# A change to a kernel

A Trainium2 kernel in Tile. Each change is traced through the code before it is run; then its result is given, and at the end why.

## The inputs

From the reference program:

~~~python
D_MODEL = 1024
BATCH = 1
SEQ = 512
DEPTH = 1
CHUNK = 64
N_META = 16
HEAD_DIM = 64
D_RW = D_MODEL // 2
H_RW = D_RW // HEAD_DIM
D_FX = D_MODEL // 2
H_FX = D_FX // HEAD_DIM
LORA_W = 64
LORA_A = 64
LORA_G = 128
D_FF = 4 * D_MODEL
QBLK = 128
C_RW = 3 * D_RW + LORA_W + LORA_A + LORA_G
C_FX = 3 * D_FX + H_FX
C_GATE = 2 * D_MODEL
C_IN = C_RW + C_FX + C_GATE
NORM_EPS = 1e-6
GN_EPS = 64e-5
DECAY_OFFSET = 0.5
kernel_name = "rwkv7_fox_gated_hybrid_trunk"
_drawn_inputs = setup_inputs
def setup_inputs(seed: int = 0) -> dict:
    key = jax.random.key(seed)
    ks = jax.random.split(key, 26)
    nrm = lambda k, shape, s: jax.random.normal(k, shape, jnp.float32) * s
    L = DEPTH
    return {
        "x": nrm(ks[0], (BATCH, SEQ, D_MODEL), 1.0),
        "meta": nrm(ks[1], (N_META, D_MODEL), 1.0),
        "norm_mix": 1.0 + nrm(ks[2], (L, D_MODEL), 0.02),
        "w_in": nrm(ks[3], (L, D_MODEL, C_IN), D_MODEL ** -0.5),
        "b_gate": nrm(ks[4], (L, C_GATE), 0.1),
        "b_f": 1.0 + nrm(ks[5], (L, H_FX), 0.5),
        "tm_mu": jax.random.uniform(ks[6], (L, C_RW), jnp.float32),
        "w0": jax.random.uniform(ks[7], (L, D_RW), jnp.float32, -4.0, 1.0),
        "w_lora_up": nrm(ks[8], (L, LORA_W, D_RW), LORA_W ** -0.5),
        "a0": nrm(ks[9], (L, D_RW), 0.1),
        "a_lora_up": nrm(ks[10], (L, LORA_A, D_RW), LORA_A ** -0.5),
        "g_lora_up": nrm(ks[11], (L, LORA_G, D_RW), LORA_G ** -0.5),
        "k_k": 0.85 + nrm(ks[12], (L, D_RW), 0.05),
        "k_a": 1.0 + nrm(ks[13], (L, D_RW), 0.05),
        "r_k": nrm(ks[14], (L, H_RW, HEAD_DIM), 0.1),
        "lnx_g": 1.0 + nrm(ks[15], (L, D_RW), 0.02),
        "lnx_b": nrm(ks[16], (L, D_RW), 0.02),
        "q_gain": 1.0 + nrm(ks[17], (L, HEAD_DIM), 0.02),
        "k_gain": 1.0 + nrm(ks[18], (L, HEAD_DIM), 0.02),
        "w_out_rw": nrm(ks[19], (L, D_RW, D_MODEL), D_RW ** -0.5),
        "w_out_fx": nrm(ks[20], (L, D_FX, D_MODEL), D_FX ** -0.5),
        "w_o": nrm(ks[21], (L, D_MODEL, D_MODEL), D_MODEL ** -0.5),
        "norm_mlp": 1.0 + nrm(ks[22], (L, D_MODEL), 0.02),
        "w_up": nrm(ks[23], (L, D_MODEL, D_FF), D_MODEL ** -0.5),
        "w_down": nrm(ks[24], (L, D_FF, D_MODEL), D_FF ** -0.5),
    }
def setup_inputs(seed=0):
    import zlib
    import numpy as np
    out = dict(_drawn_inputs(seed))
    spreads = {}
    factors = {'norm_mix': 3.954,
     'b_gate': 3.612,
     'a0': 4.921,
     'k_k': 64.0,
     'k_a': 3.592,
     'lnx_g': 186.686,
     'lnx_b': 196.254,
     'q_gain': 38.164,
     'k_gain': 38.022,
     'norm_mlp': 12.945}
    for name, (base, spread) in spreads.items():
        noise = np.random.default_rng([zlib.crc32(name.encode()), seed]).standard_normal(out[name].shape)
        drawn = base * np.exp(spread * noise) if base else spread * noise
        out[name] = __import__('jax').numpy.asarray(drawn.astype(out[name].dtype))
    for name, factor in factors.items():
        out[name] = (out[name] * factor).astype(out[name].dtype)
    return out
~~~

## The kernel

This version passes the check below. Parts that the changes do not touch are left out, as marked.

~~~python
import bisect
import math
from contextlib import ExitStack, nullcontext
import concourse.bass as bass
import concourse.tile as tile
from concourse import mybir
from concourse._compat import with_exitstack
F32 = mybir.dt.float32
F32R = mybir.dt.float32r
BF16 = mybir.dt.bfloat16
I32 = mybir.dt.int32
AF = mybir.ActivationFunctionType
ALU = mybir.AluOpType
AX = mybir.AxisListType
PSUM = bass.MemoryType.PSUM
# ... lines 16 to 18 left out
S = 512
TP = 576
PADT = TP - T
NCH = 9
# ... lines 23 to 27 left out
SLOTS = ("L0", "L1", "bkT", "Bm")
# ... lines 29 to 47 left out
def bc(ap, dim, n):
    shape = list(ap.shape)
    shape.insert(dim, n)
    return ap.unsqueeze(dim).to_broadcast(shape)
class Clock:
# ... lines 53 to 67 left out
    def ready(self, *aps):
        return max([self.w.get(a.tensor.name, 0.0) for a in aps] + [0.0])
    def book(self, eng, at, cost):
        sp = self.spans.setdefault(eng, [])
        for j in range(max(bisect.bisect_left(sp, (at, at)) - 1, 0), len(sp)):
            if sp[j][0] - at >= cost or (self.urgent and sp[j][0] > at):
                break
            at = max(at, sp[j][1])
        bisect.insort(sp, (at, at + cost))
        return at
    def read(self):
        new = self.nc.cur_bb.bb.instructions[self.seen:]
        self.seen += len(new)
        for x in new:
            outs = [o.bass_ap for o in x.outs if hasattr(o, "bass_ap")]
            ins = [o.bass_ap for o in x.ins if hasattr(o, "bass_ap")]
            if not outs:
                continue
            for o in outs:
                t = o.tensor
                if hasattr(t, "cap_key") and t.name not in self.free:
                    ring, n = self.rings.setdefault(str(t.cap_key).rsplit("_", 2)[0], []), t.tag_meta.bufs
                    self.free[t.name] = self.last(ring[-n]) if len(ring) >= n else 0.0
                    ring.append(t.name)
            names = [a.tensor.name for a in ins]
            out = outs[0].tensor.name
            eng = "Pool" if out.startswith("wlo") else str(x.engine).split(".")[-1]
            def cols(a):
# ... lines 96 to 107 stand in the diff
                self.pe = end = max(self.pe, deps) + cost
            else:
                size = max([cols(a) for a in outs + (ins if "Reduce" in str(x.opcode) else [])])
                if eng in self.RATE and "DMA" not in str(x.opcode):
                    fixed, per = self.RATE[eng]
                    end = self.book(eng, max(deps, self.last(out)), fixed + per * size) + fixed + per * size
                else:
                    cost = 0.3 + size * 128 * 4 / 2.0e5
                    end = self.book("DMA", max(deps, self.last(out)), cost) + cost + 2.0
            for o in outs:
# ... lines 118 to 122 left out
class Turns:
# ... lines 124 to 130 left out
    def run(self):
        ck = self.clock
        while self.streams:
# ... lines 134 to 137 left out
            at = next((i for i, t in enumerate(times) if t + self.ROOM[self.streams[i][0]] <= ck.pe + ck.SLACK), None)
            if at is None:
                at = min(range(len(times)), key=lambda i: times[i])
                assert times[at] < math.inf, "no stream can go on"
                ck.pe = max(ck.pe, times[at])
            s = self.streams[at]
            ck.urgent = 0 <= s[0] < 2
            with self.tc.high_priority() if ck.urgent else nullcontext():
# ... lines 146 to 149 left out
            ck.read()
@with_exitstack
def kernel_body(ctx, tc, ht, x, win, par, cst, gain, lora, wout, wo, wup, wdn, out, dbg=None):
    nc = tc.nc
    dbg = dbg or {}
    mm = nc.tensor.matmul
    act = nc.scalar.activation
    V, G, A = nc.vector, nc.gpsimd, nc.scalar
    def dump(name, ap):
        if name in dbg:
            nc.sync.dma_start(dbg[name], ap)
# ... lines 161 to 167 stand in the diff
    pr1 = cp.tile([128, 14], F32, name="pr1")
    prh = cp.tile([128, 4, 4], F32, name="prh")
    qg8 = cp.tile([128, 1], F32, name="qg8")
    eps = cp.tile([128, 1], F32, name="eps")
    even = cp.tile([128, 2], F32, name="even")
    smask = cp.tile([128, NCH, 64], BF16, name="smask")
    def rsqrt(x, pool, tag, shape, iters=3):
        y = pool.tile(shape, F32, name=tag + "y", tag=tag + "y")
# ... lines 176 to 187 left out
    def load_h(src, low, tag, bufs):
        raw = wp.tile([128, 512], F32, name=tag + "raw", bufs=bufs[0])
        asked.append(nc.sync.dma_start(raw, src))
        hi = wp.tile([128, 512], F32R, name=tag + "hi", bufs=bufs[1])
        lo = wp.tile([128, 512], F32R, name=tag + "lo", bufs=bufs[2])
        casts.append((A.copy(hi, raw), low.tensor_tensor(lo, raw, hi.bitcast(F32), ALU.subtract)))
        return hi, lo
    def load_w(src, low=(V, V)):
        return [load_h(src[:, 512 * j:512 * j + 512], low[j], "w", (4, 4, 4)) for j in range(2)]
# ... lines 197 to 214 left out
    def split(hi, lo, x):
        return A.copy(hi, x), V.tensor_tensor(lo, x, hi.bitcast(F32), ALU.subtract)
    def passes(w, x):
        return ((w[0], x[0]), (w[0], x[1]), (w[1], x[0]))
    yp = ctx.enter_context(tc.tile_pool(name="yp", bufs=1))
    kp = ctx.enter_context(tc.tile_pool(name="kp", bufs=1))
# ... lines 221 to 224 left out
    with ExitStack() as st:
# ... lines 226 to 228 left out
        def psm(name="psm"):
            return ps.tile([128, 512], F32, name=name, tag="sm", bufs=4)
# ... lines 231 to 233 left out
        rp = st.enter_context(tc.tile_pool(name="rp", bufs=1))
        def tshift(blk, dst, tag="tm"):
            tm = rp.tile([128, 1 + T], F32, name="tm", tag=tag)
            V.memset(tm[:, 0:1], 0.0)
            def evac(po, sl):
                act(tm[:, sl.start + 1:sl.stop + 1], po, AF.Copy, scale=pr[:, C_MU + blk:C_MU + blk + 1])
                return V.scalar_tensor_tensor(dst[:, sl], po, pr1[:, blk:blk + 1], tm[:, sl], ALU.mult, ALU.add)
            return evac
        V.memset(eps, 1e-6)
        tiny = rp.tile([128, 1], F32, name="tiny")
        primed, last = {}, {}
        ck = Clock(nc)
# ... lines 246 to 248 left out
        fF = kp.tile([8, T], F32, name="fF", tag="Bm", bufs=2)
# ... lines 250 to 252 left out
        lfs = [rp.tile([128, TP], F32, name=f"lf{i}", tag=("okk", "orr")[i]) for i in range(2)]
        lf, gf = (x[:, :T] for x in lfs)
        with tc.tile_pool(name="xp", bufs=2) as xp:
            ones = xp.tile([128, 128], F32, name="ones", bufs=1)
            V.memset(ones, 1.0)
            xt = [yp.tile([128, KB, HT], F32, name=f"xt{t}", tag=("y_rw", "y_fx")[t]) for t in range(2)]
# ... lines 259 to 270 left out
            nc.sync.dma_start(cs, cst)
# ... lines 272 to 282 left out
            rss = [xp.tile([128, HT], F32, name="rs", bufs=2) for t in range(2)]
# ... lines 284 to 307 left out
            def products(t, c):
                for q, po in enumerate(pos[t]):
                    for k in range(2 * c, 2 * c + 2):
                        i = 2 * q + k // 4
                        for n, (a, b) in enumerate(passes((ohi[i], olo[i]), U)):
                            mm(po, a[:, 128 * (k % 4):128 * (k % 4) + 128], b[:, k, tks[t]], start=k + n == 0, stop=k == 7 and n == 2)
            ET = mybir.EngineType
            with tc.manual_schedule(engines={ET.PE, ET.Activation, ET.DVE, ET.Pool}):
                V.memset(wf, 0.0)
                V.tensor_tensor(wf[:, :, :8], pr[:, C_FL:].rearrange("p (a b) -> p a b", b=8), bc(pr[:, C_GN:C_GN + 8], 2, 8), ALU.mult)
                V.tensor_scalar(pr1, pr[:, C_MU:C_MU + 14], -1.0, 1.0, ALU.mult, ALU.add)
                warm = psm("warm")
                for i in range(8):
                    mm(warm[:, :128], ones, ones, start=True, stop=True)
                col = [[psm(name)[:, :HT] for name in ("pss", "pf")] for t in range(2)]
                pos = [[ppj(tag)[:, :HT] for tag in tags] for tags in (("pj", "pj"), ("ch", "py"))]
                for c in range(4):
                    square(0, c)
                    for k in range(2):
                        mm(col[0][0], ones, sqs[0, c][:, k, :], start=c + k == 0, stop=c + k == 4)
# ... lines 328 to 351 left out
                A.copy(part[0], col[1][0])
                products(0, 0)
                col[1][0] = psm("pss")[:, :HT]
                mm(col[1][0], ones, part[0], start=True, stop=True)
# ... lines 356 to 378 left out
                for c in range(4):
                    products(1, c)
                    if c < 2:
                        A.copy(part[1 + c], col[c][1])
# ... lines 383 to 389 left out
                V.tensor_reduce(pick, ident.rearrange("p (g a) -> p a g", g=4)[:, :8, :], AX.X, ALU.add)
                for t in range(2):
                    pf = psm("pf")[:8, :HT]
                    mm(pf, pick, part[1 + t], start=True, stop=True)
# ... lines 394 to 397 left out
        y_rw = yp.tile([128, 4, S], F32, name="y_rw")
# ... lines 399 to 402 left out
        V.tensor_scalar(prh[:, 3, :], pr[:, C_KA:C_KA + 4], -0.5, 1.0, ALU.mult, ALU.add)
        V.tensor_scalar(qg8, pr[:, C_QG:C_QG + 1], 0.125, None, ALU.mult)
        for qd in range(4):
            for odd in range(2):
                G.memset(even[32 * qd:32 * qd + 32, odd:odd + 1], float(qd % 2 == odd))
        G.memset(smask, 1.0)
        G.memset(smask[:, :, 0:1], 0.0)
        tanh(gf, gf, scale=0.5)
# ... lines 411 to 417 stand in the diff
        hss = [slice(0, 64), slice(64, 128)]
        def banks(n):
            return ck.ring("sm", n, 4)
        chains, lent = [0], []
        def block_bank():
            free = [(ck.ring("pj", 1, 2), 0, "pj")]
            if not chains[0]:
                free += [(ck.ring(tag, 1, 1), 1, tag) for tag in ("ch", "py")]
# ... lines 426 to 443 left out
        def convert(job, raws):
# ... lines 445 to 447 left out
            for raw in raws:
                hi = wp.tile([128, 512], F32R, name="whi", bufs=4)
                lo = wp.tile([128, 512], F32R, name="wlo", bufs=4)
                after(A.copy(hi, raw), last["ACT"])
# ... lines 452 to 454 left out
        def projections(total):
            fetched, done = None, 0
            while done < total:
# ... lines 458 to 462 left out
                while cur is not None:
# ... lines 464 to 469 left out
                    for a0, a1 in parts:
                        po = None
                        n = 0
                        for k in range(KB):
                            if k % 2 == 0 or a1 - a0 > 300:
                                yield lambda f=po is None: max(ck.ready(*w[k // 4]), block_bank()[0] if f else 0.0)
# ... lines 476 to 479 left out
                            for a, b in passes(wk(w, k), U):
                                mm(po, a, b[:, k, a0:a1], start=n == 0, stop=n == 23)
                                n += 1
                        evac(po, slice(a0, a1))
# ... lines 484 to 488 left out
        def gate_job(i):
            def begin():
                def evac(po, sl):
                    gt = fp.tile([128, S], F32, name="gt")
                    act(gt, po, AF.Identity, bias=pr[:, C_BG + i:C_BG + i + 1])
                    A.dma_start(gates_d[i], gt)
# ... lines 495 to 503 left out
        def divided():
            yield chained[1]
            for k in range(2):
                split(*two(0, k), y_rw[:, k, :])
# ... lines 508 to 511 left out
            for k in range(2, 4):
                split(*two(0, k), y_rw[:, k, :])
        forgot = Event()
        def forget():
# ... lines 516 to 518 left out
            after(act(f1, f1, AF.Exp, scale=-1.0), pin)
# ... lines 520 to 595 left out
        def attention():
            for p in range(4):
# ... lines 598 to 632 left out
                def turned(i, pes):
                    for e in range(2):
# ... lines 635 to 639 left out
                        pt = psm("ppt")
# ... lines 641 to 644 left out
                        pt = pt.rearrange("p (a b) -> p a b", b=128)
# ... lines 646 to 650 left out
                def mixed():
                    yield lambda: max(ck.ready(vt, vm, pTm, *pT), banks(1))
                    py = psm("py")
# ... lines 654 to 689 left out
        def load_lora(p, part, bufs):
            raw = lora_raws.pop((p, part))
            lw = [wp.tile([128, 128], F32R, name=f"lw{part}{i}", bufs=bufs) for i in range(2)]
            after(A.copy(lw[0], raw), last["ACT"])
# ... lines 694 to 697 left out
        class Pair:
            def __init__(self, p):
                self.p, self.b0 = p, B_PAIR + 6 * p + 3
            def col(self, base):
                return pr[:, base + self.p:base + self.p + 1]
            def ask_block(self, name, i, bufs=1, need=None):
                def begin():
                    t = rp.tile([128, TP], F32, name=name, bufs=bufs)
                    setattr(self, name, t)
                    return tshift(3 * self.p + i, pad(t))
                return ask(1, self.b0 + i, begin, need=need)
            def ask_keys(self, need=None):
                self.k_in = self.ask_block("okk", 0, need=need)
                self.r_in = self.ask_block("orr", 1, need=need)
            def ask_values(self, need=None):
                self.v_in = self.ask_block("ov", 2, 2, need=need)
            def decay(self):
                p = self.p
                lw = load_lora(p, 0, 1)
                self.sg = sg = rp.tile([128, TP], F32, name="sg")
                self.tha = rp.tile([128, TP], F32, name="tha")
                dst = [pad(sg), pad(self.tha)]
                for a0, a1 in ((0, HT), (HT, T)):
                    yield lambda: max(ck.ready(lhi, llo, *lw), banks(2))
                    pos = [psm("pup")[:, :HT] for i in range(2)]
                    for n, (wi, xi) in enumerate(((0, 0), (0, 1), (1, 0))):
                        for po, hs in zip(pos, hss):
                            mm(po, lw[wi][hs], (lhi, llo)[xi][hs, 0, a0:a1], start=n == 0, stop=n == 2)
                    for i in range(2):
                        tanh(dst[i][:, a0:a1], pos[i], bias=prh[:, i, p:p + 1], scale=0.5)
                V.tensor_scalar(dst[0], dst[0], 0.5, 0.5, ALU.mult, ALU.add)
                self.lc = lc = rp.tile([128, TP], F32, name="lc")
                V.tensor_tensor_scan(lc, smask.rearrange("p a b -> p (a b)"), sg, 0.0, ALU.mult, ALU.add)
                self.P = P = rp.tile([128, NCH, 64], F32, name="P")
                act(P.rearrange("p a b -> p (a b)"), lc, AF.Exp, scale=-CDEC)
                act(lc, lc, AF.Exp, scale=CDEC)
                self.pend = rp.tile([128, NCH], F32, name="pend", bufs=4)
                V.tensor_copy(self.pend, P[:, :, 63])
            def keys(self):
                p = self.p
                okr, thr, kp, pinv = self.okk[:, PADT:], self.tha[:, PADT:], self.sg, v9(self.lc)
                self.sq = sq = rp.tile([128, TP], F32, name="sq")
                s_ = act(sq[:, :T], okr, AF.Square, scale=self.col(C_KK))
                yield lambda: max(ck.ready(sq), banks(2))
                for hc in (slice(0, HT), slice(HT, T)):
                    pq = psm("pkk")[:, :HT]
                    mm(pq, ones_blk, sq[:, hc], start=True, stop=True)
# ... lines 745 to 747 left out
                act(sq[:, :T], sq[:, :T], AF.Exp, scale=-0.5)
# ... lines 749 to 752 left out
                self.BK = BK = rp.tile([128, NCH, 2, 64], F32, name="BK", tag="BK")
                self.KT = KT = rp.tile([128, NCH, 2, 64], F32, name="KT", tag="KT")
# ... lines 755 to 757 left out
                V.tensor_tensor(KT, BK, self.P[:, :, 63:64].unsqueeze(2).to_broadcast([128, NCH, 2, 64]), ALU.mult)
            def rows(self):
                kkn, r3, P = v9(self.okk), v9(self.orr), self.P
                self.L = l0, l1 = [kp.tile([128, NCH, 128], F32, name=f"L{e}", bufs=2) for e in range(2)]
                V.scalar_tensor_tensor(l0[:, :, 1:64], kkn[:, :, 1:64], -1.0, P[:, :, 0:63], ALU.mult, ALU.mult)
                V.tensor_scalar(l0[:, :, 0:1], kkn[:, :, 0:1], -1.0, None, ALU.mult)
                A.copy(l1[hss[1], :, :64], l0[hss[1], :, :64])
                V.tensor_tensor(l0[:, :, 64:128], r3, P, ALU.mult)
                A.copy(l1[hss[1], :, 64:], l0[hss[1], :, 64:])
                G.tensor_tensor(self.sq[:, :S], self.orr[:, 64:], self.sg[:, 64:], ALU.mult)
            def bonus(self):
                rkb = rp.tile([128, 128], F32, name="rkb", tag="yT")
                after(V.tensor_scalar(rkb, ones_blk, self.col(C_RK), None, ALU.mult), last["DVE"])
                yield lambda: max(ck.ready(rkb, self.sq), banks(1))
                bp = psm("pbn")
                mm(bp, rkb, self.sq[:, :S], start=True, stop=True)
                self.bv = bv = rp.tile([128, S], F32, name="bv", bufs=2)
                V.tensor_tensor(bv, bp, self.ov[:, 64:], ALU.mult)
                act(bv, bv, AF.Identity, bias=self.col(C_LB))
            def scores(self):
                BK, L, KT = self.BK, self.L, self.KT
                self.bkT = bkT = kp.tile([128, NCH, 128], F32, name="bkT", bufs=2)
                self.Bm = Bm = kp.tile([128, NCH, 128], F32, name="Bm", bufs=2)
                for c0 in range(0, NCH, 3):
                    yield lambda: max(ck.ready(BK, *L) if c0 == 0 else 0.0, banks(2))
                    sb, sk = [psm("psr").rearrange("p (a b) -> p a b", b=128) for e in range(2)]
                    for j in range(3):
                        for sp, row, turn in ((sb, 0, 1), (sk, 1, -1)):
                            for (e, hs), os in zip(enumerate(hss), hss[::turn]):
                                mm(sp[os, j, :], BK[hs, c0 + j, row, :], L[e][hs, c0 + j, :], start=True, stop=True)
                    V.tensor_tensor(Bm[:, c0:c0 + 3, :], sb[:, :3, :], bc(tmask, 1, 3), ALU.mult)
                    for e, os in enumerate(hss[::-1]):
                        V.tensor_tensor(L[e][os, c0:c0 + 3, :], sk[os, :3, :], bc(tmask[os], 1, 3), ALU.mult)
                    yield lambda: max(ck.ready(KT), banks(1))
                    pb = psm("pbt").rearrange("p (a b) -> p a b", b=128)
                    for c in range(c0, c0 + 3):
                        nc.tensor.transpose(pb[:, c - c0, :], KT[:, c, :, :].rearrange("p a b -> p (a b)"), ident)
                    A.copy(bkT[:, c0:c0 + 3, :64], pb[:, :3, :64])
                    for hs, os in zip(hss, hss[::-1]):
# ... lines 797 to 803 stand in the diff
            At, X = (AX_[i][:, :1024].rearrange("p (a b) -> p a b", b=32) for i in range(2))
# ... lines 805 to 811 stand in the diff
            def blocks16(i):
                two = AX_[i][:, :1056].rearrange("p (b x) -> p b x", b=2)[:, :, :512]
                return two.rearrange("p b (t i) -> p b t i", i=32)[:, :, :16, :16]
            At2, X2 = blocks16(0), blocks16(1)
            tmp = rp.tile([128, 256], F32, name="tmp", tag="yT")
            for s in range(15):
                m, w = 15 - s, s + 1
                t3 = tmp[:, :2 * m * w].rearrange("p (b t j) -> p b t j", b=2, j=w)
                V.tensor_tensor(t3, At2[:, :, s + 1:, s:s + 1].to_broadcast([128, 2, m, w]), bc(X2[:, :, s, :w], 2, m), ALU.mult)
                V.tensor_tensor(X2[:, :, s + 1:, :w], X2[:, :, s + 1:, :w], t3, ALU.add)
# ... lines 822 to 867 stand in the diff
            def ppy(name):
                return ps.tile([128, 512], F32, name=name, tag="py", bufs=1)
            def new_uv(c):
                uv = rp.tile([128, 2, 2, 2, 64], F32, name="uv", bufs=2)
                pv = ppy("pvt").rearrange("p (a b) -> p a b", b=128)
                for pr_ in range(2):
                    nc.tensor.transpose(pv[:64, pr_, :], prs[pr_].ov[:, 64 * c:64 * c + 64], ident)
                for e in range(2):
                    A.copy(uv[hss[1 - e], :, e, :, :], bc(pv[:64, :2, 64 * e:64 * e + 64], 1, 2))
                return uv
            yield lambda: math.inf if lent else max(ck.ready(Tt, prs[1].bkT), ck.ring("py", 1, 1))
            uv = new_uv(0)
            for e, hs in enumerate(hss):
                V.memset(uv[hs, 1, e, :, :], 0.0)
            for c in range(NCH):
                yield lambda: max(ck.ready(uv), ck.ring("ch", 1, 1) if c == 0 else 0.0)
# ... lines 884 to 896 stand in the diff
                    nxt = new_uv(c + 1)
                    if c == NCH - 2:
                        values_read[g].done = True
                        if g == 0:
                            seconds[0].ask_values()
                    SP = rp.tile([128, 2, 64], F32, name="SP")
                    for e, hs in enumerate(hss):
                        for pr_ in range(2):
                            act(SP[hs, pr_], uv[hs, 1, e, pr_], AF.Copy, scale=prs[pr_].pend[hs, c:c + 1])
                yield lambda: max(ck.ready(uv), ck.ring("py", 1, 1))
                if c < NCH - 1:
                    for pr_ in range(2):
                        for e, hs in enumerate(hss):
                            mm(ch[hs, 2, pr_, :], prs[pr_].bkT[:, c, 64 * e:64 * e + 64], uv[:, 0, e, pr_, :], start=True, stop=True)
                    for e, hs in enumerate(hss):
                        V.tensor_tensor(nxt[hs, 1, e], ch[hs, 2], SP[hs], ALU.add)
                if c > 0:
# ... lines 914 to 923 stand in the diff
                if c < NCH - 1:
                    uv = nxt
            chained[g].done = True
            chains[0] -= 1
        def group_norm(g, y, c0, prs, lws):
            st1 = rp.tile([128, 2, 4], F32, name="st1")
            V.tensor_reduce(st1, y, AX.X, ALU.add)
            V.tensor_scalar(st1, st1, 1.0 / 64, None, ALU.mult)
            V.tensor_tensor(y, y, bc(st1, 3, 64), ALU.subtract)
            ysq = rp.tile([128, 2, 4, 64], F32, name="ysq", tag="Ain")
            act(ysq, y, AF.Square)
            st2 = rp.tile([128, 2, 4], F32, name="st2")
# ... lines 936 to 948 stand in the diff
            for pr_ in range(2):
# ... lines 950 to 956 stand in the diff
            normalised[g][c0 // 4].done = True
        inverted = [Event() for g in range(2)]
        values_read = [Event() for g in range(2)]
        seconds = []
        chained = [Event() for g in range(2)]
        def recurrent():
            pairs = [Pair(p) for p in range(4)]
# ... lines 964 to 966 left out
            for g in range(2):
                prs = pairs[2 * g:2 * g + 2]
                for j, q in enumerate(prs):
# ... lines 970 to 972 left out
                    if j == 0:
                        prs[1].ask_keys(done)
                        prs[1].ask_values()
# ... lines 976 to 978 left out
                    q.rows()
# ... lines 980 to 983 left out
                    if j == 0:
                        yield from prs[1].decay()
# ... lines 986 to 991 left out
                yield from inverse(g, [q.Bm for q in prs], (lambda: pairs[2].ask_keys(inverted[0])) if g == 0 else lambda: None)
                inverted[g].done = True
                turns.add(0, chain(g, prs))
# ... lines 995 to 1007 left out
        dump("y_rw", y_rw.rearrange("p a b -> p (a b)"))
# ... lines 1009 to 1014 left out
    def ppd():
        tag = ("pj", "pj", "ch", "py")[wide[0] % 4]
        wide[0] += 1
        return ps.tile([128, 512], F32, name="pd", tag=tag, bufs=2 if tag == "pj" else 1)
    with ExitStack() as st:
# ... lines 1020 to 1024 left out
        for m in range(KB):
            w = ahead.pop() if ahead else load_w(wout[m])
            pp = []
            for br in range(2):
                g = mp.tile([128, S], F32, name=f"gl{br}", bufs=2)
                nc.sync.dma_start(g, gates_d[8 * br + m])
                act(g, g, AF.Tanh, scale=0.5)
                po = ppo()
                n = 0
                for k in range(4 * br, 4 * br + 4):
                    for a, b in passes(wk(w, k), (0, 1)):
                        mm(po, a, ys[k][:, b, :], start=n == 0, stop=n == 11)
# ... lines 1037 to 1040 left out
            merged = act(mhi[:, m, :], pp[0], AF.Copy, scale=0.5)
# ... lines 1042 to 1052 left out
        for j in range(2):
            we = yp.tile([128, 2, 2, 512], F32R, name=f"we{j}", tag=("y_rw", "y_fx")[j])
# ... lines 1055 to 1080 left out
        def turned(i, xt):
            tk = slice(128 * i, 128 * i + 128)
            for j in range(2):
                kk = slice(4 * j, 4 * j + 4)
                pt = ppd().rearrange("p (b c) -> p b c", c=128)
# ... lines 1086 to 1090 left out
        for i in range(4):
# ... lines 1092 to 1105 left out
            for j in range(2):
                cols = slice(512 * j, 512 * j + 512)
# ... lines 1108 to 1114 left out
    with ExitStack() as st:
# ... lines 1116 to 1141 left out
        B11, B12, B22, B21, T1, T2, T3, T4 = range(8)
# ... lines 1143 to 1145 left out
        ready = []
        sums = {}
# ... lines 1148 to 1181 left out
        for p0, n_pairs in zip(FIRST, SLICES):
# ... lines 1183 to 1191 left out
            for n, b_ in enumerate(blocks):
# ... lines 1193 to 1201 left out
                if n % 2 == 0:
                    R = yp.tile([128, 8, 256], F32, name="R", tag=("y_rw", "y_fx")[n // 2 % 2])
# ... lines 1204 to 1209 left out
            def product(x, left, start, stop, end=False):
                for j in range(n_pairs):
                    fill(1)
                    w = ready.pop(0)
# ... lines 1214 to 1222 left out
                    for i, k, u in order:
                        rows, cols = parts(x)[i]
                        for n, (a, c) in enumerate(passes((fhi, flo), u)):
                            mm(x[i][:, cols], a[:, k, left, 128 * rows:128 * rows + 128], c[:, cols], start=start and k == 0 and n == 0,
# ... lines 1227 to 1231 left out
            def gathered(v, left):
                for i, x in enumerate(own(left)):
                    if first:
                        A.copy(v[:, i], x)
                    else:
                        V.tensor_tensor(v[:, i], v[:, i], x, ALU.add)
            def add(a, b, i, x, op, cols=WHOLE):
                h = hr[a][b][:, i, cols]
                V.tensor_tensor(h, h, x[:, cols], op)
            def store(a, b, i, cols=WHOLE, queue=nc.sync):
                r0 = 256 * a + 128 * i
                queue.dma_start(out[r0:r0 + 128, 512 * b:512 * b + 512][:, cols], hr[a][b][:, i, cols])
            def added(a, b, left, op, end=False):
                xs = own(left, end)
                for n, (x, (i, cols)) in enumerate(zip(xs, parts(xs))):
                    add(a, b, i, x, op, cols)
                    if end:
                        store(a, b, i, cols, nc.scalar if n == 1 else nc.sync)
# ... lines 1250 to 1274 left out
def host_layout(x, meta, norm_mix, w_in, b_gate, b_f, tm_mu, w0, w_lora_up, a0, a_lora_up, g_lora_up, k_k, k_a, r_k,
                lnx_g, lnx_b, q_gain, k_gain, w_out_rw, w_out_fx, w_o, norm_mlp, w_up, w_down):
    import numpy as np
# ... lines 1278 to 1282 left out
    cols = [rw[:, 1536:]]
    for p in range(4):
        s = slice(128 * p, 128 * p + 128)
        cols += [fx[:, 512 * j:512 * j + 512][:, s] for j in (0, 1, 2)]
        cols += [rw[:, 512 * j:512 * j + 512][:, s] for j in (1, 0, 2)]
    win = blocks(np.concatenate(cols + [gt], axis=1))
# ... lines 1289 to 1296 left out
    par += [np.concatenate([q_gain[0]] * 2), np.concatenate([k_gain[0]] * 2)]
    par += list(b_gate[0].reshape(16, 128))
    bf = np.zeros(128, b_f.dtype)
    bf[:8] = b_f[0]
    par.append(bf)
    par += list(norm_mix[0].reshape(8, 128))
    par += list(fx[:, 1536:].reshape(8, 128, 8).transpose(0, 2, 1).reshape(64, 128))
    i = np.arange(128)
# ... lines 1305 to 1311 stand in the diff
        "ht": np.concatenate([meta, x[0]], axis=0).T.reshape(4, 2, 128, 2, HT).transpose(3, 0, 2, 1, 4).reshape(2, 4, 128, 2 * HT),
        "x": x[0],
        "win": win,
        "par": np.stack(par, axis=1),
        "cst": cst,
        "gain": norm_mlp,
        "lora": np.stack([np.concatenate([w_lora_up[0], a_lora_up[0]], axis=0), g_lora_up[0]], axis=1)
# ... lines 1319 to 1324 left out
def kernel(**inputs):
    import numpy as np
    import concourse.bacc as bacc
    from concourse.bass_utils import run_bass_kernel_spmd
    packed = host_layout(**{k: np.asarray(v) for k, v in inputs.items()})
    nc = bacc.Bacc("TRN2", target_bir_lowering=False, num_devices=1, dynamic_dma_scratch_size=1024)
    arrays, args = {}, []
    for name, a in packed.items():
        a = np.ascontiguousarray(a)
# ... lines 1334 to 1340 left out
~~~

## The check

Each version is built for the chip and then run in the instruction-level simulator with its race detector on. The run must end, and the outputs must be finite and agree with the reference within bounds. A version can fail by a data race, a semaphore race, a deadlock, NaN or inf, wrong values, a read of memory that it has not written, or a refusal by the build. The simulator fills memory that was never written with NaN and refuses most reads of bytes that still belong to an earlier tile. Tile gives a tile its slot at its first write; tiles of one tag take their slots in the order in which the code first writes them, while other ready work may be reordered; a deadlock over slots is found when the kernel is built. The race detector takes semaphore waits and drains, with what follows from them, as order. Queue order serves between TensorE's matmuls and transposes, except in the row-tile case below; on another engine it does not order a compute instruction's write after an earlier compute instruction's read, whatever the distance. It also counts as data races, when nothing orders them, two engines on one PSUM bank and 32-partition quadrant, reads included; two matmuls from different row tiles of one tiling mode into one bank and quadrant; and two Pool instructions in which different Q7 cores both read or both write the same 16 partitions, the cores being counted from each operand's start partition. A wait on an engine's compute instruction covers its earlier compute instructions. Most reads of SBUF or PSUM bytes last written under another tensor's name are refused, padding included.

## Change 1, to the kernel above

~~~diff
--- before.py
+++ after.py
@@ -96,12 +96,12 @@
                 return math.prod(n for _, n in a.ap[1:])
             deps = max([self.w.get(n, 0.0) for n in names] + [self.free.get(out, 0.0)])
             if eng == "PE":
-                n = max(cols(outs[0]), 64)
-                big = tuple(x.tile_size) == (128, 128)
+                n = cols(outs[0])
+                rows, width = x.tile_size
                 if ins[0].dtype == F32R:
                     cost = n / 2400 + 0.013
                 else:
-                    cost = n / 600 if big else n / 1200
+                    cost = n / 600 * max(rows * width / 16384, 1 / 4)
                 if self.form != tuple(x.tile_size):
                     self.form = tuple(x.tile_size)
                     cost += 0.1
@@ -161,7 +161,7 @@
     cp = ctx.enter_context(tc.tile_pool(name="cp", bufs=1))
     wp = ctx.enter_context(tc.tile_pool(name="wp", bufs=2))
     dr = ctx.enter_context(tc.tile_pool(name="dr", bufs=1, space=DRAM))
-    cs = cp.tile([128, 576], F32, name="cs")
+    cs = cp.tile([128, 544], F32, name="cs")
     pr = cp.tile([128, N_PAR], F32, name="pr")
     ident, ones_blk, tmask, cmask = (cs[:, 128 * i:128 * i + 128] for i in range(4))
     mask16 = cs[:, 512:]
@@ -411,7 +411,7 @@
         V.tensor_scalar(gf, gf, 0.5, 0.5, ALU.mult, ALU.add)
         split(lhi[:, B_GD, :], llo[:, B_GD, :], gf)
         fp = st.enter_context(tc.tile_pool(name="fp", bufs=1))
-        Tt = rp.tile([128, 2, NCH, 64], F32, name="Tt")
+        Tt = rp.tile([128, NCH, 2, 64], F32, name="Tt")
         G.memset(Tt, 0.0)
         ck.read()
         turns = Turns(tc, ck)
@@ -797,7 +797,6 @@
                         A.copy(bkT[hs, c0:c0 + 3, 64:], pb[os, :3, 64:])
         def inverse(g, Bms, late):
             n2 = 2 * NCH
-            low = [(slice(64 * e, 64 * e + 32), slice(64 * e + 32, 64 * e + 64)) for e in range(2)]
             Ain = rp.tile([128, 32, 32], F32, name="Ain", tag="Ain")
             G.memset(Ain[:, :, n2:], 0.0)
             AX_ = [rp.tile([128, 1152], F32, name=f"AX{i}", tag=("BK", "KT")[i]) for i in range(2)]
@@ -805,7 +804,7 @@
             G.memset(X, 0.0)
             G.memset(AX_[1][:, 0:1024:33], 1.0)
             for pr_ in range(2):
-                dst = Ain[:, :, NCH * pr_:NCH * pr_ + NCH].rearrange("p t n -> p n t")
+                dst = Ain[:, :, pr_:n2:2].rearrange("p t n -> p n t")
                 V.tensor_scalar(dst, Bms[pr_][:, :, :32], even[:, 0:1], None, ALU.mult)
                 V.scalar_tensor_tensor(dst, Bms[pr_][:, :, 32:64], even[:, 1:2], dst, ALU.mult, ALU.add)
             V.transpose(At, Ain)
@@ -822,46 +821,58 @@
             TT = rp.tile([128, 32, 32], F32, name="TT", tag="Ain")
             V.transpose(TT, X)
             V.transpose(At, X.rearrange("p t j -> p j t"))
-            Tt2 = Tt.rearrange("p a b c -> p (a b) c")
-            Dn, W2 = (AX_[i].rearrange("p (a b) -> p a b", b=64) for i in (1, 0))
-            for dst, src in ((Tt2, TT), (Dn, At)):
-                for odd in range(2):
-                    V.tensor_scalar(dst[:, :, 32 * odd:32 * odd + 32], src[:, :, :n2].rearrange("p t n -> p n t"), even[:, odd:odd + 1], None, ALU.mult)
-            def six(name, b0, lhs, rhs):
-                ps_ = psm(name)[:, :384].rearrange("p (a b) -> p a b", b=64)
-                for n in range(b0, b0 + 6):
-                    for hs in hss:
-                        mm(ps_[hs, n - b0, :], lhs(n)[hs], rhs(n)[hs], start=True, stop=True)
-                return ps_
-            for b0 in range(0, n2, 6):
-                yield lambda: max(ck.ready(Dn), banks(1))
-                p1 = six("pw", b0, lambda n: Bms[n // NCH][:, n % NCH, :64], lambda n: Dn[:, n, :])
-                V.tensor_tensor(W2[:, b0:b0 + 6, :], p1, bc(mask16, 1, 6), ALU.mult)
-            for b0 in range(0, n2, 6):
-                yield lambda: max(ck.ready(W2), banks(2))
-                p1 = six("pw", b0, lambda n: Tt2[:, n, :], lambda n: W2[:, n, :])
-                p2 = six("pw", b0, lambda n: W2[:, n, :], lambda n: Tt2[:, n, :])
-                V.tensor_tensor(Dn[:, b0:b0 + 6, :], Dn[:, b0:b0 + 6, :], p1, ALU.add)
-                V.tensor_tensor(Tt2[:, b0:b0 + 6, :], Tt2[:, b0:b0 + 6, :], p2, ALU.add)
-            W = rp.tile([128, n2, 32], F32, name="W", tag="orr")
+            for odd in range(2):
+                to = slice(32 * odd, 32 * odd + 32)
+                V.tensor_scalar(Tt[:, :, 0, to], TT[:, :, 0:n2:2].rearrange("p t n -> p n t"), even[:, odd:odd + 1], None, ALU.mult)
+                for hs, os in zip(hss, hss[::-1]):
+                    act(Tt[os, :, 1, to], TT[hs, :, 1:n2:2].rearrange("p t n -> p n t"), AF.Copy, scale=even[hs, odd:odd + 1])
+            LIVE = NCH - 1
+            Dn, W2 = (AX_[i][:, :64 * LIVE].rearrange("p (a b) -> p a b", b=32) for i in (1, 0))
+            V.tensor_copy(Dn, At[:, :, 2:n2].rearrange("p t n -> p n t"))
+            qs = [slice(32 * q, 32 * q + 32) for q in range(4)]
+            cells = [(2 * c + pr_ - 2, pr_, c) for c in range(1, NCH) for pr_ in range(2)]
+            def home(q, pr_):
+                return qs[q ^ (2 * pr_)]
+            def half(q):
+                return qs[q % 2]
+            def bank(name):
+                return psm(name).rearrange("p (a b) -> p a b", b=32)
+            yield lambda: max(ck.ready(Dn), banks(1))
+            p1 = bank("pw")
+            for n, pr_, c in cells:
+                for q in range(4):
+                    mm(p1[home(q, pr_), n, :], Bms[pr_][qs[q], c, half(q)], Dn[qs[q], n, :], start=True, stop=True)
+            V.tensor_tensor(W2, p1, bc(mask16, 1, 2 * LIVE), ALU.mult)
+            yield lambda: max(ck.ready(W2, Tt), banks(2))
+            p1, p2 = bank("pw"), bank("pw")
+            for n, pr_, c in cells:
+                for q in range(4):
+                    mm(p1[qs[q], n, :], Tt[home(q, pr_), c, pr_, half(q)], W2[home(q, pr_), n, :], start=True, stop=True)
+            for n, pr_, c in cells:
+                for q in range(4):
+                    mm(p2[qs[q], n, :], W2[qs[q], n, :], Tt[qs[q], c, pr_, half(q)], start=True, stop=True)
+            V.tensor_tensor(Dn, Dn, p1, ALU.add)
+            T2 = Tt.rearrange("p c a b -> p (c a) b")[:, 2:, :]
+            for odd in range(2):
+                to = T2[:, :, 32 * odd:32 * odd + 32]
+                V.scalar_tensor_tensor(to, p2, even[:, odd:odd + 1], to, ALU.mult, ALU.add)
+            W = rp.tile([128, 2 * LIVE, 32], F32, name="W", tag="orr")
             chains[0] += 1
             late()
-            yield lambda: max(ck.ready(Dn, Tt2), banks(2))
-            pws = [psm("pw")[:, :NCH * 32].rearrange("p (a b) -> p a b", b=32) for pr_ in range(2)]
-            for pr_ in range(2):
-                for c in range(NCH):
-                    for r0, r1 in low:
-                        mm(pws[pr_][r1, c, :], Bms[pr_][r0, c, 32:64], Dn[r0, NCH * pr_ + c, :32], start=True, stop=True)
-                for r0, r1 in low:
-                    A.copy(W[r1, NCH * pr_:NCH * pr_ + NCH], pws[pr_][r1])
-            yield lambda: max(ck.ready(W), banks(2))
-            pws = [psm("pw2")[:, :NCH * 32].rearrange("p (a b) -> p a b", b=32) for pr_ in range(2)]
-            for pr_ in range(2):
-                for c in range(NCH):
-                    for r0, r1 in low:
-                        mm(pws[pr_][r0, c, :], W[r1, NCH * pr_ + c, :], Tt[r1, pr_, c, 32:64], start=True, stop=True)
-                for r0, r1 in low:
-                    A.copy(Tt[r0, pr_, :, 32:64], pws[pr_][r0])
+            yield lambda: max(ck.ready(Dn, Tt), banks(1))
+            p1 = bank("pw")
+            for n, pr_, c in cells:
+                for q in (0, 2):
+                    mm(p1[home(q + 1, pr_), n, :], Bms[pr_][qs[q], c, 32:64], Dn[qs[q], n, :], start=True, stop=True)
+            for q in (1, 3):
+                A.copy(W[qs[q]], p1[qs[q]])
+            yield lambda: max(ck.ready(W), banks(1))
+            p1 = bank("pw2")
+            for n, pr_, c in cells:
+                for q in (0, 2):
+                    mm(p1[home(q, pr_), n, :], W[home(q + 1, pr_), n, :], Tt[home(q + 1, pr_), c, pr_, 32:64], start=True, stop=True)
+            for q in (0, 2):
+                A.copy(T2[qs[q], :, 32:64], p1[qs[q]])
         def chain(g, prs):
             y = y_rw[:, 2 * g:2 * g + 2, :].rearrange("p a (b c) -> p a b c", c=64)
             lws = [load_lora(2 * g + pr_, 1, 2) for pr_ in range(2)]
@@ -884,13 +895,13 @@
                 ch = ps.tile([128, 512], F32, name="pch", tag="ch", bufs=1)[:, :384].rearrange("p (a b c) -> p a b c", b=2, c=64)
                 for pr_ in range(2):
                     for e, hs in enumerate(hss):
-                        mm(ch[hs, 0, pr_, :], prs[pr_].L[e][:, c, :64], uv[:, 1, e, pr_, :], start=True, stop=True)
+                        mm(ch[hss[e ^ pr_], 0, pr_, :], prs[pr_].L[e][:, c, :64], uv[:, 1, e, pr_, :], start=True, stop=True)
                 Rs = rp.tile([128, 2, 64], F32, name="Rs")
                 V.tensor_copy(Rs, ch[:, 0])
                 yield lambda: ck.ready(Rs)
                 for pr_ in range(2):
-                    for hs in hss:
-                        mm(ch[hs, 1, pr_, :], Tt[hs, pr_, c, :], Rs[hs, pr_], start=True, stop=True)
+                    for e, hs in enumerate(hss):
+                        mm(ch[hs, 1, pr_, :], Tt[hss[e ^ pr_], c, pr_, :], Rs[hss[e ^ pr_], pr_], start=True, stop=True)
                 for e, hs in enumerate(hss):
                     V.tensor_copy(uv[hs, 0, e], ch[hs, 1])
                 if c < NCH - 1:
@@ -914,10 +925,10 @@
                     py = v9(ppy("pyy"))
                     for pr_ in range(2):
                         for e, hs in enumerate(hss):
-                            mm(py[hs, pr_, :], prs[pr_].L[e][:, c, 64:128], uv[:, 1, e, pr_, :], start=pr_ == 0, stop=False)
+                            mm(py[hss[e ^ pr_], pr_, :], prs[pr_].L[e][:, c, 64:128], uv[:, 1, e, pr_, :], start=pr_ == 0, stop=False)
                     for pr_ in range(2):
                         for e, hs in enumerate(hss):
-                            mm(py[hs, pr_, :], prs[pr_].Bm[hs, c, 64:128], uv[hs, 0, e, pr_, :], start=False, stop=pr_ == 1)
+                            mm(py[hss[e ^ pr_], pr_, :], prs[pr_].Bm[hs, c, 64:128], uv[hs, 0, e, pr_, :], start=False, stop=pr_ == 1)
                     A.copy(y[:, :, c - 1, :], py[:, :2, :])
                 if c in (4, 8):
                     turns.add(4, group_norm(g, y[:, :, c - 4:c, :], c - 4, prs, lws))
@@ -936,13 +947,13 @@
             V.tensor_reduce(st2, ysq, AX.X, ALU.add)
             V.tensor_scalar(st2, st2, 1.0 / 64, 64e-5, ALU.mult, ALU.add)
             rs = rsqrt(st2, rp, "rsg", [128, 2, 4])
-            V.tensor_tensor(y, y, bc(rs, 3, 64), ALU.mult)
-            yield lambda: max(ck.ready(y_rw), banks(3))
-            pts = [psm("pyt").rearrange("p (a b) -> p a b", b=128) for pr_ in range(2)]
+            yn = ysq.rearrange("p a i d -> p (a i d)").rearrange("p (i a d) -> p i a d", i=4, a=2)
+            V.tensor_tensor(yn.rearrange("p i a d -> p a i d"), y, bc(rs, 3, 64), ALU.mult)
+            yield lambda: max(ck.ready(ysq), banks(2))
+            pt = psm("pyt").rearrange("p (a b) -> p a b", b=128)
             pos = psm("pg").rearrange("p (a b) -> p a b", b=256)
-            for pr_ in range(2):
-                for i in range(4):
-                    nc.tensor.transpose(pts[pr_][:64, i, :], y[:, pr_, i, :], ident)
+            for i in range(4):
+                nc.tensor.transpose(pt[:, i, :], yn[:, i].rearrange("p a d -> p (a d)"), ident)
             for pr_ in range(2):
                 for n, (a, b) in enumerate(passes(lws[pr_], [x[:, 1, NM + 64 * c0:NM + 64 * c0 + 256] for x in (lhi, llo)])):
                     mm(pos[:, pr_, :], a, b, start=n == 0, stop=n == 2)
@@ -950,7 +961,7 @@
                 p = 2 * g + pr_
                 yT = rp.tile([128, 4, 64], F32, name="yT", bufs=1)
                 for e, hs in enumerate(hss):
-                    A.copy(yT[hs], pts[pr_][:64, :, 64 * e:64 * e + 64])
+                    A.copy(yT[hs], pt[hss[pr_], :, hss[e ^ pr_]])
                 yf = yT.rearrange("p a b -> p (a b)")
                 V.scalar_tensor_tensor(yf, yf, pr[:, C_LG + p:C_LG + p + 1], prs[pr_].bv[:, 64 * c0:64 * c0 + 256], ALU.mult, ALU.add)
                 V.tensor_tensor(y_rw[:, p, 64 * c0:64 * c0 + 256], yf, pos[:, pr_, :], ALU.mult)
@@ -1305,7 +1316,7 @@
     tm = np.concatenate([(i[:, None] % 64) < i[None, :64], (i[:, None] % 64) <= i[None, :64]], axis=1)
     cst = np.concatenate([np.eye(128), i[:, None] // 64 == i[None, :] // 64, tm,
                           np.where(i[None, :] > i[:, None], -1e30, 0.0),
-                          (i[:, None] // 16 % 4 == i[None, :64] // 16 + 1) & (i[:, None] // 16 % 2 == 1)], axis=1).astype(np.float32)
+                          (i[:, None] // 16 % 2 == 1) & (i[None, :32] < 16)], axis=1).astype(np.float32)
     wo_ = np.concatenate([w_out_rw[0], w_out_fx[0]], axis=0)
     wd = w_down[0].reshape(16, 2, 128, 2, 512).transpose(1, 3, 0, 2, 4).reshape(4, 2048, 512)[[0, 1, 3, 2]]
     return {
~~~

### Trace

1. Hunks in order.
- Clock.read: PE cost from `cols` and `tile_size`; this changes stream order.
- `cs` 576→544 columns; `mask16 = cs[:, 512:]` becomes [128, 32].
- `Tt` becomes [128, 9, 2, 64].
- `low` removed.
- `Ain` columns interleaved, index 2c+pr_.
- inverse body: `Tt` filled by V and ACT; `Dn`, `W2` are [128, 16, 32] views of `AX_[1]`, `AX_[0]`; five matmul rounds of 32×32 blocks into "sm" banks; `W` [128, 16, 32], tag "orr".
- chain: halves of `ch`, `Tt`, `Rs` swapped by `e ^ pr_`.
- `py` outputs swapped the same way.
- group_norm: result goes into `ysq` (tag "Ain"); one bank `pt` instead of two.
- `yT` copy reads `pt[hss[pr_], :, hss[e ^ pr_]]`.
- Host: last block of `cst` is 32 wide.

2. Constants. `cst` width is 128·4 + 32 = 544, equal to `cs`. `tm` is 64+64 = 128 wide. The new mask is 1 where (partition//16) is odd and column < 16, the lower-left 16×16 of a 32-block. The old mask selected the same blocks at 64 width. Consistent.

3. Clock. `rows, width = x.tile_size` unpacks the pair that the old `tuple(x.tile_size) == (128, 128)` compared. The cost feeds scheduling estimates.

4. `Tt` fill. `pr_:n2:2` with n2 = 18 gives 9 columns, matching `Bms[pr_]` with 9 chunks. `act(Tt[os, :, 1, to], TT[hs, :, 1:n2:2]..., scale=even[hs, ...])` has input and scale on the same start partition, 0 or 64, and output on the other half. So pair 1's block from quadrant q lands in quadrant q^2 = `home(q, 1)`. All four quadrants of both pairs are written, and `even` is written by the `G.memset` loop beforehand. `V.tensor_copy(Dn, At[:, :, 2:n2]...)` reads `AX_[0]` and writes `AX_[1][:, :512]`; they are different tiles. `X` there was last read by the two transposes. `W2` overwrites `AX_[0][:, :512]` after that copy has read it, a write-after-read that Tile tracks by tile history.

5. `cells`: c=1 gives n=0 (pr_ 0) and n=1 (pr_ 1); c=4 gives 6, 7; c=8 gives 14, 15. Sixteen cells × 32 fp32 = 512 columns = 2048 bytes, one bank. `Dn[:, n]` is `At` index n+2 = 2c+pr_. `T2 = ...[:, 2:, :]` has index (2c+pr_)−2 = n. The indices agree.

6. Round 1: `mm(p1[home(q, pr_), n, :], Bms[pr_][qs[q], c, half(q)], Dn[qs[q], n, :])`. Operands are 32 partitions × 32 columns. The Trainium skill, "TensorE: Matmul & The Clock Gate", states that the row tile follows the operands' SBUF start partition and the column tile follows the output's PSUM start partition. Start 96 is among the listed positions. Row tile = q, output quadrant = q ^ (2·pr_).
- n=0, pr_=0: (row, quadrant) = (0,0), (1,1), (2,2), (3,3), columns 0–31.
- n=1, pr_=1: (0,2), (1,3), (2,0), (3,1), columns 32–63.
- n=2 repeats n=0 at columns 64–95; n=15 repeats n=1 at columns 480–511.
Do two row tiles write one bank and quadrant? Quadrant 0 of `p1` receives row tile 0 at n=0 and row tile 2 at n=1; quadrant 2 receives row 2, then row 0. All are in 32×32 mode and in one tile, `p1 = bank("pw")`.

7. Is anything ordering those two writes? The matmul (n=0, q=0) and the matmul (n=1, q=2) are six instructions apart on TensorE. The inputs of the second are `Bms[1]` and `Dn`, neither produced from the first, so no semaphore chain passes through another engine. No `yield`, drain or read of `p1` stands inside the loop; `V.tensor_tensor(W2, p1, ...)` follows all 64 matmuls. Tile gives two TensorE instructions queue order only, and the check does not accept queue order across row tiles. The Trainium skill, "PSUM — Partial Sum Buffer", says that different row tiles may not access one bank at once, that software has to synchronise them, and that such a pair on one bank and quadrant raises a collision even at disjoint columns. The old `six` wrote `ps_[hs]` from `lhs(n)[hs]`, each row tile to its own quadrants, and the old last rounds used a bank per pair, `pws[pr_]`. This conflict is new and stands on every schedule.

8. Round 2. First loop: `p1[qs[q]]` from operands at `home(q, pr_)`. Quadrant 0 gets row 0 (n=0) and row 2 (n=1): the same conflict. Second loop: `p2[qs[q]]` from `qs[q]`, row equals quadrant, clean. Values: pair 1's `W2` and `Tt` both sit at home positions, `half(q)` is unchanged by q^2, and `even[:, odd]` puts `p2` on the diagonal block of `T2`.

9. Round 3: rows q ∈ {0, 2}, output `home(q + 1, pr_)`. Pair 0 gives (0,1), (2,3); pair 1 gives (0,3), (2,1). Quadrant 1 gets rows 0 and 2, a third instance. Quadrants 1 and 3 are written for all 16 cells, so `A.copy(W[qs[q]], p1[qs[q]])` reads written bytes. Round 4: pair 0 gives (1,0), (3,2); pair 1 gives (3,2), (1,0). Each quadrant has one row tile; clean.

10. Chunk 0 is dropped from the refinement (`LIVE = NCH - 1`), so `Tt[:, 0]` holds only the 16-block inverses. At c=0, `Rs` is `L[e][:, 0, :64]` times `uv[:, 1, e]`: the state half is memset to 0, and the other half multiplies values of the left padding plus meta tokens. With real tokens only in the last 16 positions of chunk 0, the 16-block inverse would suffice. `T`, `NM` and `pad` are in lines left out.

11. chain. `mm(ch[hss[e ^ pr_], 0, ...], L[e][:, c, :64], ...)` uses 128 rows, one row tile. Next, `mm(ch[hs, 1, pr_, :], Tt[hss[e ^ pr_], ...], Rs[hss[e ^ pr_], pr_])`: `ch[0:64]` gets rows 0–63 for pr_=0 and rows 64–127 for pr_=1, two instructions apart in bank "ch". Two row tiles of the 64×64 mode share a bank and quadrants. `mm(py[hss[e ^ pr_], ...], Bm[hs, ...], uv[hs, ...])` does likewise: `py[0:64]` gets rows 0–63, then rows 64–127. The flags hold: pr_=0 with `start` clears both halves, and pr_=1 overwrites its own cleared columns.

12. group_norm. `yn` overwrites `ysq` after `tensor_reduce(st2, ysq)` has read it, inside one tile. `pt[:, i, :]` has partitions (a, d) and columns (half, token). Pair pr_, head e lies at partitions `hss[pr_]`, columns `hss[e ^ pr_]`, which is what the copy reads. Two "sm" banks match `banks(2)`. `W` shrinks from 2304 to 2048 bytes per partition, so space does not grow.

13. Weighing. Shapes, indices and first writes hold, and no build rule appears broken by the printed lines. The fault certain on every schedule is the cross-row-tile write into one bank and quadrant. It should be met first in round 1 of `inverse(0)`, at `mm(p1[home(q, pr_), n, :], ...)`, then in rounds 2 and 3 and in chain. Wrong values from chunk 0 are only possible and come later. The forecast is a data race on PSUM.

Verdict before the run: it fails with a data race (chance of passing: 10 in 100).

### Result

The version failed with a data race.

~~~text
PsumBankConflict: PSUM bank conflict (core 0): PE WRITE(pw_1518) and the earlier PE WRITE(pw_1518) both use PSUM bank 2, partitions 64-95, and nothing orders them: the earlier instruction is PE instruction #738 and engine PE is only synchronized with PE instructions through #682. PSUM collision: two Tensor Engine matmuls from different row tiles (stationary operands at SBUF partitions 64 and 0, tiling mode 32x32) write the same PSUM bank quadrant (partitions 64-95 and 64-95) without ordering. The PE array runs different row tiles of one tiling mode concurrently; on trn2 this is NRT error 1004 (PSUM_COLLISION) at 4 or more fp32 columns per matmul and silently wrong sums at 1-2 columns.
Prior Instruction I-1521 :  PE Matmult out=[dt.float32@pw_1518_set+32768:[[512, 32], [1, 32]]] in=[dt.float32@AX1_1268_set+73728:[[1152, 32], [1, 32]], dt.float32@Bm_666_set+73856:[[1152, 32], [1, 32]]] start_tensor_calc=True stop_tensor_calc=True tile_size=(32, 32) tile_position=(64, 64) 
Current Instruction I-1523 :  PE Matmult out=[dt.float32@pw_1518_set+32800:[[512, 32], [1, 32]]] in=[dt.float32@AX1_1268_set+32:[[1152, 32], [1, 32]], dt.float32@Bm_1077_set+128:[[1152, 32], [1, 32]]] start_tensor_calc=True stop_tensor_calc=True tile_size=(32, 32) tile_position=(0, 64) 
~~~

## Trying a fix

Step 7 found it: PE #738 (row 64, pair 0) and I-1523 (row 0, pair 1, `Bm_1077`) write `pw_1518`, bank 2, partitions 64-95, PE synchronized only through #682. Crossed writes need a bank per pair, and steps 8, 9 and 11 name the others.

~~~diff
--- before.py
+++ after.py
@@ -838,19 +838,23 @@
             def bank(name):
                 return psm(name).rearrange("p (a b) -> p a b", b=32)
-            yield lambda: max(ck.ready(Dn), banks(1))
-            p1 = bank("pw")
+            mine = [slice(pr_, 2 * LIVE, 2) for pr_ in range(2)]
+            yield lambda: max(ck.ready(Dn), banks(2))
+            p1 = [bank("pw") for pr_ in range(2)]
             for n, pr_, c in cells:
                 for q in range(4):
-                    mm(p1[home(q, pr_), n, :], Bms[pr_][qs[q], c, half(q)], Dn[qs[q], n, :], start=True, stop=True)
-            V.tensor_tensor(W2, p1, bc(mask16, 1, 2 * LIVE), ALU.mult)
-            yield lambda: max(ck.ready(W2, Tt), banks(2))
-            p1, p2 = bank("pw"), bank("pw")
+                    mm(p1[pr_][home(q, pr_), n, :], Bms[pr_][qs[q], c, half(q)], Dn[qs[q], n, :], start=True, stop=True)
+            for m, p in zip(mine, p1):
+                V.tensor_tensor(W2[:, m, :], p[:, m, :], bc(mask16, 1, LIVE), ALU.mult)
+            yield lambda: max(ck.ready(W2, Tt), banks(3))
+            p1 = [bank("pw") for pr_ in range(2)]
+            p2 = bank("pw")
             for n, pr_, c in cells:
                 for q in range(4):
-                    mm(p1[qs[q], n, :], Tt[home(q, pr_), c, pr_, half(q)], W2[home(q, pr_), n, :], start=True, stop=True)
+                    mm(p1[pr_][qs[q], n, :], Tt[home(q, pr_), c, pr_, half(q)], W2[home(q, pr_), n, :], start=True, stop=True)
             for n, pr_, c in cells:
                 for q in range(4):
                     mm(p2[qs[q], n, :], W2[qs[q], n, :], Tt[qs[q], c, pr_, half(q)], start=True, stop=True)
-            V.tensor_tensor(Dn, Dn, p1, ALU.add)
+            for m, p in zip(mine, p1):
+                V.tensor_tensor(Dn[:, m, :], Dn[:, m, :], p[:, m, :], ALU.add)
             T2 = Tt.rearrange("p c a b -> p (c a) b")[:, 2:, :]
             for odd in range(2):
@@ -860,11 +864,12 @@
             chains[0] += 1
             late()
-            yield lambda: max(ck.ready(Dn, Tt), banks(1))
-            p1 = bank("pw")
+            yield lambda: max(ck.ready(Dn, Tt), banks(2))
+            p1 = [bank("pw") for pr_ in range(2)]
             for n, pr_, c in cells:
                 for q in (0, 2):
-                    mm(p1[home(q + 1, pr_), n, :], Bms[pr_][qs[q], c, 32:64], Dn[qs[q], n, :], start=True, stop=True)
-            for q in (1, 3):
-                A.copy(W[qs[q]], p1[qs[q]])
+                    mm(p1[pr_][home(q + 1, pr_), n, :], Bms[pr_][qs[q], c, 32:64], Dn[qs[q], n, :], start=True, stop=True)
+            for m, p in zip(mine, p1):
+                for q in (1, 3):
+                    A.copy(W[qs[q], m, :], p[qs[q], m, :])
             yield lambda: max(ck.ready(W), banks(1))
             p1 = bank("pw2")
@@ -899,10 +904,12 @@
                 Rs = rp.tile([128, 2, 64], F32, name="Rs")
                 V.tensor_copy(Rs, ch[:, 0])
-                yield lambda: ck.ready(Rs)
+                yield lambda: max(ck.ready(Rs), ck.ring("py", 1, 1))
+                us = (ch[:, 1, 0, :], ppy("pu")[:, :64])
                 for pr_ in range(2):
                     for e, hs in enumerate(hss):
-                        mm(ch[hs, 1, pr_, :], Tt[hss[e ^ pr_], c, pr_, :], Rs[hss[e ^ pr_], pr_], start=True, stop=True)
-                for e, hs in enumerate(hss):
-                    V.tensor_copy(uv[hs, 0, e], ch[hs, 1])
+                        mm(us[pr_][hs, :], Tt[hss[e ^ pr_], c, pr_, :], Rs[hss[e ^ pr_], pr_], start=True, stop=True)
+                for pr_ in range(2):
+                    for e, hs in enumerate(hss):
+                        V.tensor_copy(uv[hs, 0, e, pr_], us[pr_][hs, :])
                 if c < NCH - 1:
                     nxt = new_uv(c + 1)
@@ -926,8 +933,8 @@
                     for pr_ in range(2):
                         for e, hs in enumerate(hss):
-                            mm(py[hss[e ^ pr_], pr_, :], prs[pr_].L[e][:, c, 64:128], uv[:, 1, e, pr_, :], start=pr_ == 0, stop=False)
+                            mm(py[hs, pr_, :], prs[pr_].L[e][:, c, 64:128], uv[:, 1, e, pr_, :], start=pr_ == 0, stop=False)
                     for pr_ in range(2):
                         for e, hs in enumerate(hss):
-                            mm(py[hss[e ^ pr_], pr_, :], prs[pr_].Bm[hs, c, 64:128], uv[hs, 0, e, pr_, :], start=False, stop=pr_ == 1)
+                            mm(py[hs, pr_, :], prs[pr_].Bm[hs, c, 64:128], uv[hs, 0, e, pr_, :], start=False, stop=pr_ == 1)
                     A.copy(y[:, :, c - 1, :], py[:, :2, :])
                 if c in (4, 8):
@@ -962,5 +969,5 @@
                 yT = rp.tile([128, 4, 64], F32, name="yT", bufs=1)
                 for e, hs in enumerate(hss):
-                    A.copy(yT[hs], pt[hss[pr_], :, hss[e ^ pr_]])
+                    A.copy(yT[hs], pt[hss[pr_], :, hs])
                 yf = yT.rearrange("p a b -> p (a b)")
                 V.scalar_tensor_tensor(yf, yf, pr[:, C_LG + p:C_LG + p + 1], prs[pr_].bv[:, 64 * c0:64 * c0 + 256], ALU.mult, ALU.add)
~~~

Within each PSUM tile, every quadrant now receives a single row tile per tiling mode: crossed rounds use a bank per pair, `pu` takes pair 1 in chain, and `py` is uncrossed. At most three of four "sm" banks are taken at once. The "py" slot has one more tenant per chunk, and `ysq`, which now lives across a yield under tag "Ain", could deadlock under the moved schedule. Wrong values from chunk 0 were hidden so far. Passing looks likelier than not. Chance of passing: 77 in 100.

The patched version passed the check.

The run bears out the cause and cures the fault in the simulator; no chip ran it. The patch keeps the crossed rounds but gives up the swap on `py`, and the bank that both pairs shared in round 1, in the first loop of round 2, in round 3 and in the chain's `Tt` product. The cause's "Crossed writes need a bank per pair" is too strong: round 4 also writes quadrants other than its operands' and keeps one bank for both pairs, since each quadrant sees one row tile. A wait between the writes would serve too. "At most three" is what one round allocates, not a bound on "sm" banks in use. The chain hunks were not tested alone.

## Why change 1 failed

The rule is in the message and in the Trainium skill, "PSUM — Partial Sum Buffer": matmuls from different row tiles of one tiling mode may not write one bank and quadrant unsynchronised, and disjoint columns do not help. In the first kernel `six` and the last rounds, like the chain's `hs` to `hs` products, gave each quadrant of a bank one row tile. By that page a chip would be harmed too: at 32 fp32 columns such a pair raises error 1004 (not run).

The trace in hindsight. Steps 6 and 7 decided it: they listed (row, quadrant) per cell and found no order across row tiles. Step 7's example pair was quadrant 0; the message names quadrant 2, listed in step 6 and completed first, at (n=1, q=0).

Step 10 rested on left-out `T`, `NM`, `pad`; the patched version keeps `LIVE = NCH - 1`, which settles that doubt for the simulator. The chain conflicts of step 11 were never reached by a run that still had them.

To carry over. When a change sends small tiled matmuls to an output quadrant other than their operands' start partition, or merges per-pair PSUM banks into one, list (row tile, output quadrant) for every matmul into that bank. Within one tiling mode, each quadrant must see one row tile unless a wait or an explicit drain stands between the writes.
